# A change to a kernel

A Trainium2 kernel in Tile for eight cores. Each change is traced through the code before it is run; then its result is given, and at the end why.

## The inputs

From the reference program:

~~~python
D_MODEL = 2048
BATCH = 1
SEQ = 512
DEPTH = 1
MIX_WIDTH = D_MODEL
GROUP_WIDTH = MIX_WIDTH // 2
ML_HEADS = 4
ML_HEAD_DIM = GROUP_WIDTH // ML_HEADS
RET_HEADS = 4
RET_HEAD_DIM = GROUP_WIDTH // RET_HEADS
SB_HEADS = 16
SB_HEAD_DIM = D_MODEL // SB_HEADS
CHUNK = 128
Q_BLOCK = 128
CONV_WIDTH = 4
FFN_HIDDEN = -(-8 * D_MODEL // (3 * 256)) * 256
IN0_WIDTH = 8 * GROUP_WIDTH + 2 * ML_HEADS
ROPE_BASE = 10000.0
EPS = 1e-6
kernel_name = "hybrid_mlstm_retention_stickbreaking_block"
_drawn_inputs = setup_float32
def setup_float32(seed: int = 0) -> dict:
    key = jax.random.key(0)
    ks = jax.random.split(key, 24)
    f32 = jnp.float32
    dense = lambda k, fi, fo: jax.random.normal(k, (fi, fo), f32) * (fi ** -0.5)
    gain = lambda k, n: 1.0 + 0.02 * jax.random.normal(k, (n,), f32)
    b_gates0 = jnp.concatenate([
        0.1 * jax.random.normal(ks[3], (ML_HEADS,), f32),
        jnp.linspace(3.0, 6.0, ML_HEADS, dtype=f32) + 0.1 * jax.random.normal(ks[4], (ML_HEADS,), f32),
    ])
    return {
        "x": jax.random.normal(ks[0], (BATCH, SEQ, D_MODEL), f32),
        "norm_mix0": gain(ks[1], D_MODEL),
        "w_in0": dense(ks[2], D_MODEL, IN0_WIDTH),
        "b_gates0": b_gates0,
        "w_conv0": jax.random.normal(ks[5], (CONV_WIDTH, 2 * GROUP_WIDTH), f32) * (CONV_WIDTH ** -0.5),
        "g_ml0": gain(ks[6], GROUP_WIDTH),
        "g_ret0": gain(ks[7], GROUP_WIDTH),
        "w_out0": dense(ks[8], MIX_WIDTH, D_MODEL),
        "norm_ffn0": gain(ks[9], D_MODEL),
        "w_gu0": dense(ks[10], D_MODEL, 2 * FFN_HIDDEN),
        "w_down0": dense(ks[11], FFN_HIDDEN, D_MODEL),
        "norm_mix1": gain(ks[12], D_MODEL),
        "w_qkv1": dense(ks[13], D_MODEL, 3 * D_MODEL),
        "w_out1": dense(ks[14], D_MODEL, D_MODEL),
        "norm_ffn1": gain(ks[15], D_MODEL),
        "w_gu1": dense(ks[16], D_MODEL, 2 * FFN_HIDDEN),
        "w_down1": dense(ks[17], FFN_HIDDEN, D_MODEL),
        "final_norm": gain(ks[18], D_MODEL),
    }
def setup_float32(seed=0):
    import zlib
    import numpy as np
    out = dict(_drawn_inputs(seed))
    spreads = {}
    factors = {'g_ml0': 7.412, 'g_ret0': 7.071, 'norm_ffn0': 4.227, 'final_norm': 2.843}
    for name, (base, spread) in spreads.items():
        noise = np.random.default_rng([zlib.crc32(name.encode()), seed]).standard_normal(out[name].shape)
        drawn = base * np.exp(spread * noise) if base else spread * noise
        out[name] = __import__('jax').numpy.asarray(drawn.astype(out[name].dtype))
    for name, factor in factors.items():
        out[name] = (out[name] * factor).astype(out[name].dtype)
    return out
def setup_inputs():
    return {k: jnp.asarray(v).astype(jnp.bfloat16) for k, v in setup_float32(0).items()}
~~~

## The kernel

This version passes the check below.

~~~python
import numpy as np
from concourse import mybir
import concourse.bass as bass
BF = mybir.dt.bfloat16
F32 = mybir.dt.float32
ALL8 = [list(range(8))]
ACT = mybir.ActivationFunctionType
OP = mybir.AluOpType
EPS = 1e-6
PSUM = bass.MemoryType.PSUM
D, S, GW, FH = 2048, 512, 1024, 5632
KT = D // 128
T = 256
MAIN = 640
def input_shard_spec():
    s = ("core_a", "core_b", "hbm")
    return {
        "x": (None, None, s),
        "norm_mix0": (s,),
        "w_out0": (None, s),
        "w_down0": (None, s),
        "norm_ffn0": (s,),
        "final_norm": (s,),
    }
def _tables():
    import ml_dtypes
    i = np.arange(128)
    ident = np.eye(128, dtype=np.float32)
    tri = (i[:, None] <= i[None, :]).astype(np.float32)
    big = np.where(i[:, None] > i[None, :], 1e30, 0.0).astype(np.float32)
    pc = np.zeros((8, 32), np.float32)
    for c in range(8):
        f = 1.0 if c < 4 else 0.0
        h = c % 4
        pc[c, 0] = 0.5 * f
        pc[c, 1] = 30.0 * (1 - f)
        pc[c, 2] = f
        pc[c, 3] = 1 - f
        pc[c, 4] = (1 - f) * np.log(1.0 - 2.0 ** (-5.0 - 2.0 * h))
        pc[c, 5] = (1 - f) / 256.0
        if f:
            pc[c, 6 + h] = 1.0
            pc[c, 14 + 4 + h] = 1.0
        pc[c, 22] = c % 2
        pc[c, 23] = 1 - c % 2
        pc[c, 27] = 1 - f
    pc = np.repeat(pc[:, None, :], 128, axis=1).reshape(8 * 128, 32)
    inv = 10000.0 ** (-np.arange(0, 256, 2, dtype=np.float64) / 256)
    ang = inv[:, None] * np.arange(S)[None, :]
    rope = np.zeros((2, 128, 2, S), np.float32)
    rope[0, :, 0] = 1.0
    rope[1, :, 0] = np.cos(ang)
    rope[1, :, 1] = np.sin(ang)
    rope = np.repeat(rope[:, None], 4, axis=1).reshape(8 * 128, 2 * S)
    return big.astype(ml_dtypes.bfloat16), np.ascontiguousarray(pc), rope.astype(ml_dtypes.bfloat16), np.concatenate([ident, tri], axis=1).astype(ml_dtypes.bfloat16)
def kernel(tc, ins, outs):
    nc = tc.nc
    V, A, PE, G, SP = nc.vector, nc.scalar, nc.tensor, nc.gpsimd, nc.sync
    pid = nc.partition_id()
    big_np, pc_np, rope_np, identb_np = _tables()
    identb_d = nc.inline_tensor(identb_np, name="identb_tab")
    big_d = nc.inline_tensor(big_np, name="big_tab")
    pc_d = nc.inline_tensor(pc_np, name="percore_tab")
    rope_d = nc.inline_tensor(rope_np, name="rope_tab")
    hidx = pid % 4
    wbase = pid * 256 + (pid // 4) * 3072
    x = ins["x"][0]
    w_conv0 = ins["w_conv0"]
    w_in, w_gu, w_dn, w_o = ins["w_in0"], ins["w_gu0"], ins["w_down0"], ins["w_out0"]
    from contextlib import ExitStack
    es = ExitStack()
    with es:
        P = es.enter_context(tc.tile_pool(name="persist", bufs=1))
        PS = es.enter_context(tc.tile_pool(name="psum", bufs=2, space=PSUM))
        early = ExitStack()
        E_ = early.enter_context(tc.tile_pool(name="early", bufs=1))
        W = early.enter_context(tc.tile_pool(name="work", bufs=1))
        def psA():
            return PS.tile([128, 512], F32, name="psA", tag="A", bufs=3)
        def psT(dt=F32, shape=None):
            return PS.tile(shape or [128, 512], dt, name="psT", tag="T", bufs=2)
        def psN():
            return PS.tile([128, 512], F32, name="psN", tag="N", bufs=1)
        def psM():
            return PS.tile([128, 512], F32, name="psM", tag="M", bufs=2)
        warm = P.tile([128, 1], F32, name="warm")
        V.memset(warm[:], 0.0)
        A.activation(warm[:], warm[:], ACT.Tanh)
        win = [P.tile([128, KT, 256], BF, name=f"win{j}") for j in range(4)]
        def load_win(j, c0, c1, eng=SP):
            step = KT // 4
            for c in range(c0, c1):
                eng.dma_start(
                    out=win[j][:, c * step:(c + 1) * step, 0:256],
                    in_=w_in[c * step * 128:(c + 1) * step * 128, bass.ds(wbase + j * 1024, 256)].rearrange("(k p) c -> p k c", p=128))
        idtri = P.tile([128, 256], BF, name="idtri")
        identb = idtri[:, 0:128]
        xown = E_.tile([128, 4, 256], BF, name="xown")
        rows0 = E_.tile([2, 128], BF, name="rows0")
        def load_xown(t0, t1):
            SP.dma_start(out=xown[:, t0:t1, :], in_=x[t0 * 128:t1 * 128, :].rearrange("(t p) c -> p t c", p=128))
        with tc.high_priority():
            load_xown(0, 1)
            SP.dma_start(out=idtri[:], in_=identb_d[:, :])
            SP.dma_start(out=rows0[:], in_=ins["norm_mix0"].rearrange("(k p) -> k p", p=128))
            load_xown(1, 2)
            load_xown(2, 4)
        wgo = E_.tile([128, 2, 8], BF, name="wgo")
        with tc.high_priority():
            load_win(0, 0, 1, A)
            A.dma_start(out=wgo[:], in_=w_in[bass.ds(pid * 256, 256), 8192:8200].rearrange("(m p) c -> p m c", p=128))
            load_win(0, 1, 2, A)
        rows = E_.tile([32, 128], BF, name="rows")
        V.memset(rows[:], 0.0)
        bigb = P.tile([128, 128], BF, name="bigb")
        pc = P.tile([128, 32], F32, name="pc")
        bg = P.tile([128, 8], BF, name="bg")
        wz = P.tile([128, 512], BF, name="wz")
        V.memset(wz[:], 0.0)
        wps = PS.tile([128, 512], F32, name="psM", tag="M", bufs=2)
        for _ in range(4):
            PE.matmul(wps[:], wz[:, 0:128], wz[:], start=True, stop=True)
        PE.matmul(wps[:, 0:256], wz[:, 0:128], wz[:, 0:256], start=True, stop=True)
        rope = E_.tile([128, 2, S], BF, name="rope")
        def load_rest():
            gate_on(win[0][:, KT // 2, 0:1], xs0[0][:, 0, 0:1])
            load_win(0, 2, 4)
            gate_on(rows[0:2, 0:1], xs0[0][0:2, 0, 0:1])
            for qk_ in range(2):
                A.dma_start(out=rows[qk_ * 8:qk_ * 8 + 8, :],
                            in_=w_conv0[:, bass.ds(hidx * 256 + qk_ * 1024, 256)].rearrange("j (k p) -> j k p", p=128))
            A.dma_start(out=pc[:], in_=pc_d[bass.ds(pid * 128, 128), :])
            load_win(1, 0, 4)
            SP.dma_start(out=bg[:], in_=ins["b_gates0"].rearrange("(o c) -> o c", o=1).to_broadcast([128, 8]))
            SP.dma_start(out=rows[16:18, :], in_=ins["norm_ffn0"].rearrange("(k p) -> k p", p=128))
            A.dma_start(out=rows[18:20, :], in_=ins["g_ml0"][bass.ds(hidx * 256, 256)].rearrange("(k p) -> k p", p=128))
            A.dma_start(out=rows[20:22, :], in_=ins["g_ret0"][bass.ds(hidx * 256, 256)].rearrange("(k p) -> k p", p=128))
            SP.dma_start(out=bigb[:], in_=big_d[:, :])
            load_win(2, 0, 4)
            load_win(3, 0, 1)
            SP.dma_start(out=rope[:].rearrange("p a s -> p (a s)"), in_=rope_d[bass.ds(pid * 128, 128), :])
            load_win(3, 1, 4)
        gfin = P.tile([128, 256], BF, name="gfin")
        wo = E_.tile([128, KT, 256], BF, name="wo")
        CH = ((0, 2), (2, 3))
        wgc = [[P.tile([128, KT, n * 128], BF, name=f"wg{c}_{g}") for g in range(2)] for c, (i0, n) in enumerate(CH)]
        def load_wg(c, g, q):
            i0, n = CH[c]
            SP.dma_start(out=wgc[c][g][:, q * 8:(q + 1) * 8, :],
                         in_=w_gu[q * 1024:(q + 1) * 1024, bass.ds(pid * MAIN + i0 * 128 + g * FH, n * 128)].rearrange("(k p) c -> p k c", p=128))
        WDJ = (2, 0, 1)
        wtl = [win[3][:].rearrange("p k c -> p (k c)")[:, g * 2048:(g + 1) * 2048].rearrange("p (k c) -> p k c", c=128) for g in range(2)]
        def wd(kk):
            return win[WDJ[kk // KT]][:, kk % KT, :]
        def load_wd(q):
            n = min(KT, 44 - q * KT)
            SP.dma_start(out=win[WDJ[q]][:, 0:n, :], in_=w_dn[q * KT * 128:(q * KT + n) * 128, :].rearrange("(k p) c -> p k c", p=128))
        def load_wtl():
            for g in range(2):
                SP.dma_start(out=wtl[g], in_=w_gu[:, bass.ds((pid // 2) * 128 + 5120 + g * FH, 128)].rearrange("(k p) c -> p k c", p=128))
        big = bigb[:]
        trif = P.tile([128, 128], F32, name="trif")
        tri = trif[:]
        identf = P.tile([128, 128], F32, name="identf")
        onesf = P.tile([128, 128], F32, name="onesf")
        V.memset(onesf[:], 1.0)
        ident, ones = identf[:], onesf[:]
        ones128 = P.tile([128, 128], BF, name="ones128")
        V.memset(ones128[:], 1.0)
        onesb = P.tile([128, 1], BF, name="onesb")
        V.memset(onesb[:], 1.0)
        ones256 = E_.tile([128, 1], BF, name="ones256")
        V.memset(ones256[:], 1.0 / 256.0)
        gmix_ps = psT(BF, [128, 1024])
        PE.transpose(gmix_ps[:, 0:2], rows0[:], idtri[0:2, 0:2])
        gmix = E_.tile([128, 2], F32, name="gmix")
        V.tensor_copy(gmix[:], gmix_ps[:, 0:2])
        cw = E_.tile([128, 4, 4], F32, name="cw")
        dg = E_.tile([128, 4, 2, 128], BF, name="dg")
        prm2 = P.tile([128, 24], F32, name="prm2")
        gffn = prm2[:, 16:18]
        gh1 = P.tile([128, 2], F32, name="gh1")
        gh2 = P.tile([128, 2], F32, name="gh2")
        def dgs():
            for j in range(4):
                for i in range(2):
                    G.tensor_scalar(dg[:, j, i, :], identb, cw[:, j, 2 + i:3 + i], None, OP.mult)
        def params2():
            dgs()
            V.tensor_scalar(gh1[:], prm2[:, 18:20], pc[:, 2:3], 0.5, OP.mult, OP.mult)
            V.tensor_scalar(gh2[:], prm2[:, 20:22], pc[:, 3:4], 0.5, OP.mult, OP.mult)
        def params():
            pp = psT(BF, [128, 1024])
            PE.transpose(pp[:, 0:32], rows[:], idtri[0:32, 0:32])
            V.tensor_copy(prm2[:, 0:22], pp[:, 0:22])
            V.tensor_scalar(cw[:].rearrange("p j (q e) -> p j q e", q=2), prm2[:, 0:16].rearrange("p (q j e) -> p j q e", q=2, j=4), pc[:, 2:3], None, OP.mult)
            V.tensor_scalar(cw[:, 3, :], cw[:, 3, :], pc[:, 27:28], None, OP.add)
        xs1 = [E_.tile([128, 2, 128], BF, name=f"xs1_{t}") for t in range(2)]
        xs0 = [E_.tile([128, 2, 128], BF, name=f"xs0_{t}") for t in range(2)]
        xT0 = [E_.tile([128, 8, 2, 128], BF, name=f"xT0_{t}") for t in range(2)]
        xT1 = [E_.tile([128, 8, 2, 128], BF, name=f"xT1_{t}") for t in range(2)]
        sg = E_.tile([128, 4, 9], F32, name="sg")
        sga = E_.tile([128, 8, 36], F32, name="sga")
        pre = E_.tile([128, 4, 3 + S], BF, name="pre")
        V.memset(pre[:, :, 0:3], 0.0)
        qk = E_.tile([128, 2, 2, S], BF, name="qk")
        vt = E_.tile([128, 4, 256], BF, name="vt")
        rstd = P.tile([128, 4], F32, name="rstd")
        rstd16 = P.tile([128, 4], BF, name="rstd16")
        lf = E_.tile([128, 4], F32, name="lf")
        lfs = E_.tile([128, 4], F32, name="lfs")
        zrow = E_.tile([128, 1], F32, name="zrow")
        V.memset(zrow[:], 0.0)
        V.memset(lfs[:, 0:1], 0.0)
        cc_ = E_.tile([128, 4], F32, name="ccol")
        Mx = E_.tile([128, S], F32, name="Mx")
        x1T = P.tile([128, 2, S], BF, name="x1T")
        xres = E_.tile([128, 2, S], BF, name="xres")
        xrg = E_.tile([128, 2, S], BF, name="xrg")
        ysend = [E_.tile([128, 2, T], BF, name=f"ysend{h}") for h in range(2)]
        yall = [E_.tile([128, 8, 2, T], BF, name=f"yall{h}") for h in range(2)]
        hsend = [P.tile([128, 2, T], BF, name=f"hsend{h}") for h in range(2)]
        hall = [P.tile([128, 8, 2, T], BF, name=f"hall{h}") for h in range(2)]
        ssend = [E_.tile([128, 2], F32, name=f"ssend{h}") for h in range(2)]
        sall = [P.tile([128, 8, 2], F32, name=f"sall{h}") for h in range(2)]
        r2 = [P.tile([128, T], F32, name=f"r2_{h}") for h in range(2)]
        epsc = P.tile([128, 1], F32, name="epsc")
        V.memset(epsc[:], EPS)
        negh = P.tile([128, 1], F32, name="negh")
        V.memset(negh[:], -0.5)
        def bcast_prep(cols):
            hi = P.tile([128, 2], BF, name="bchi", bufs=3)
            lo = P.tile([128, 2], BF, name="bclo", bufs=3)
            V.tensor_copy(hi[:], cols)
            V.tensor_tensor(lo[:], cols, hi[:], OP.subtract)
            return hi, lo
        def bcast_rows(dst_ps, hilo):
            for j in range(2):
                for u, part in enumerate(hilo):
                    PE.matmul(dst_ps[:, j * 128:(j + 1) * 128], part[:, j:j + 1].to_broadcast([128, 128]), identb, start=(j == 0 and u == 0), stop=(u == len(hilo) - 1), skip_group_check=True)
        cst = {}
        def own_xT(h):
            if h == 0:
                pts = [PS.tile([128, 4, 256], BF, name="psA", tag="A", bufs=3) for _ in range(2)]
                for tt in range(2):
                    for m in range(2):
                        PE.transpose(pts[tt][:, 0, m * 128:(m + 1) * 128], xown[:, tt, m * 128:(m + 1) * 128], identb)
                for tt in range(2):
                    for m in range(2):
                        V.tensor_scalar(xs0[tt][:, m, :], pts[tt][:, 0, m * 128:(m + 1) * 128], gmix[:, m:m + 1], None, OP.mult)
                    if tt == 0:
                        cst["xs0"] = nc.cur_bb.bb.instructions[-1]
                for tt in range(2):
                    A.activation(xres[:, :, tt * 128:(tt + 1) * 128], pts[tt][:, 0, :].rearrange("p (m t) -> p m t", m=2), ACT.Copy)
                return
            pt = psT(BF, [128, 4, 256])
            for tt in range(2):
                for m in range(2):
                    PE.transpose(pt[:, tt, m * 128:(m + 1) * 128], xown[:, 2 + tt, m * 128:(m + 1) * 128], identb)
            for tt in range(2):
                for m in range(2):
                    V.tensor_scalar(xs1[tt][:, m, :], pt[:, tt, m * 128:(m + 1) * 128], gmix[:, m:m + 1], None, OP.mult)
            for tt in range(2):
                A.activation(xres[:, :, T + tt * 128:T + (tt + 1) * 128], pt[:, tt, :].rearrange("p (m t) -> p m t", m=2), ACT.Copy)
        def xcols(h, k, tt):
            return (xT0, xT1)[h][tt][:, k // 2, k % 2, :]
        def own_gates():
            gp = psM()
            for g in range(4):
                for m in range(2):
                    PE.matmul(gp[:, g * 8:(g + 1) * 8], (xs0, xs1)[g // 2][g % 2][:, m, :], wgo[:, m, :], start=(m == 0), stop=(m == 1))
            V.tensor_copy(sg[:, :, 0:8], gp[:, 0:32].rearrange("p (g c) -> p g c", c=8))
        def own_ss():
            for t in range(4):
                sq = W.tile([128, 256], BF, name="sqx", bufs=2)
                V.scalar_tensor_tensor(sq[:], xown[:, t, :], 1.0 / D, xown[:, t, :], OP.mult, OP.mult, accum_out=sg[:, t, 8:9])
        def stats_x():
            gs = E_.tile([128, 4, 9], F32, name="gs")
            V.reduce_sum(gs[:].rearrange("p g c -> p (g c)"), sga[:].rearrange("p r c -> p c r"), axis=mybir.AxisListType.X)
            G.tensor_scalar(rstd[:].unsqueeze(2), gs[:, :, 8:9], EPS, None, OP.add)
            G.tensor_tensor(rstd[:], rstd[:], negh[:].to_broadcast([128, 4]), OP.pow)
            G.tensor_copy(rstd16[:], rstd[:])
            cst["gs"] = gs
        def rb_x_prep(h):
            cst["rbp", h] = (rstd16[:, 2 * h:2 * h + 2],)
        def rb_x(h):
            rb_ps = psM()
            bcast_rows(rb_ps, cst["rbp", h])
            rb = W.tile([128, T], F32, name="rb", bufs=2)
            A.activation(rb[:], rb_ps[:, 0:T], ACT.Copy)
            cst["rb", h] = rb
        def proj_T(h, j):
            ps = psA()
            if h == 0 and j == 0:
                for kc, tt in ((0, 0), (1, 0), (0, 1), (1, 1), (2, 0), (2, 1), (3, 0), (3, 1)):
                    for k in range(4 * kc, 4 * kc + 4):
                        for e in range(2):
                            PE.matmul(ps[:, e * T + tt * 128:e * T + (tt + 1) * 128], win[j][:, k, e * 128:(e + 1) * 128], xcols(h, k, tt),
                                      start=(k == 0 and e == 0 and tt == 0), stop=(k == KT - 1), skip_group_check=True)
                        if k % 2 == 1 and not (k == KT - 1 and tt == 1):
                            yield
            else:
                for k in range(KT):
                    for e in range(2):
                        for tt in range(2):
                            PE.matmul(ps[:, e * T + tt * 128:e * T + (tt + 1) * 128], win[j][:, k, e * 128:(e + 1) * 128], xcols(h, k, tt),
                                      start=(k == 0 and e == 0 and tt == 0), stop=(k == KT - 1), skip_group_check=True)
                    if k < KT - 1:
                        yield
            if h == 0 and j == 0:
                cst["q0"] = ps
            else:
                evac_T(h, j, ps)
            yield
        def evac_T(h, j, ps):
            ps3 = ps[:].rearrange("p (e t) -> p e t", e=2)
            rb3 = cst["rb", h][:].unsqueeze(1).to_broadcast([128, 2, T])
            if j < 2:
                V.tensor_tensor(pre[:, 2 * j:2 * j + 2, 3 + h * T:3 + (h + 1) * T], ps3, rb3, OP.mult)
            else:
                og = W.tile([128, 2, T], BF, name="og")
                V.tensor_tensor(og[:], ps3, rb3, OP.mult)
                cst["og", h] = og
                ogate(h)
        def qk_chain(h, j):
            ts_ = slice(h * T, (h + 1) * T)
            o0 = h * T
            th = W.tile([128, 2, T], BF, name="th", tag="big", bufs=5)
            if h == 0 and j == 1:
                cps = psT()
                acc = cps[:].rearrange("p (e t) -> p e t", e=2)
                for e in range(2):
                    for t in range(4):
                        PE.matmul(acc[:, e, :], dg[:, t, e, :], pre[:, 2 * j + e, o0 + t:o0 + t + T], start=(e == 0 and t == 0), stop=(t == 3), skip_group_check=True)
            else:
                acc_t = W.tile([128, 2, T], BF, name="acc", tag="big", bufs=5)
                acc = acc_t[:]
                for e in range(2):
                    i = 2 * j + e
                    V.tensor_scalar(acc[:, e, :], pre[:, i, o0 + 3:o0 + 3 + T], cw[:, 3, i:i + 1], None, OP.mult)
                    for t in range(3):
                        V.scalar_tensor_tensor(acc[:, e, :], pre[:, i, o0 + t:o0 + t + T], cw[:, t, i:i + 1], acc[:, e, :], OP.mult, OP.add)
            A.activation(th[:], acc, ACT.Tanh, bias=pc[:, 1:2], scale=pc[:, 0:1])
            qs = W.tile([128, 2, T], BF, name="qs", tag="big", bufs=5)
            V.scalar_tensor_tensor(qs[:], th[:], 1.0, acc, OP.add, OP.mult)
            ra = W.tile([128, 2, T], BF, name="ra", tag="big", bufs=5)
            rs = W.tile([128, 2, T], BF, name="rs", tag="big", bufs=5)
            V.tensor_tensor(ra[:], qs[:], rope[:, 0, ts_].unsqueeze(1).to_broadcast([128, 2, T]), OP.mult)
            V.tensor_tensor(rs[:], qs[:], rope[:, 1, ts_].unsqueeze(1).to_broadcast([128, 2, T]), OP.mult)
            V.tensor_tensor(qk[:, j, 0, ts_], ra[:, 0, :], rs[:, 1, :], OP.subtract)
            V.tensor_tensor(qk[:, j, 1, ts_], ra[:, 1, :], rs[:, 0, :], OP.add)
        def proj_v(h):
            for tt in range(2):
                g = 2 * h + tt
                ps = psA()
                for k in range(KT):
                    PE.matmul(ps[:, 0:256], xcols(h, k, tt), win[2][:, k, :], start=(k == 0), stop=(k == KT - 1))
                    if k % 2 == 1 and k < KT - 1:
                        yield
                vs = W.tile([128, 256], F32, name="vs", bufs=2)
                vm = W.tile([128, 1], F32, name="vm", bufs=2)
                A.activation(vs[:], ps[:, 0:256], ACT.Copy, scale=rstd[:, g:g + 1], accum_out=vm[:])
                G.tensor_scalar(vm[:], vm[:], pc[:, 5:6], -1.0, OP.mult, OP.mult)
                A.activation(vt[:, g, :], vs[:], ACT.Identity, bias=vm[:])
                yield
        def gates_a():
            gall = W.tile([128, 4, 8], F32, name="gall")
            V.tensor_tensor(gall[:], cst["gs"][:, :, 0:8], rstd[:].unsqueeze(2).to_broadcast([128, 4, 8]), OP.mult)
            V.tensor_tensor(gall[:], gall[:], bg[:].unsqueeze(1).to_broadcast([128, 4, 8]), OP.add)
            prod = W.tile([128, 2, 4, 8], F32, name="gprod")
            for u in range(2):
                V.tensor_tensor(prod[:, u], gall[:], pc[:, 6 + 8 * u:14 + 8 * u].unsqueeze(1).to_broadcast([128, 4, 8]), OP.mult)
            igf = E_.tile([128, 2, 4], F32, name="igf")
            V.reduce_sum(igf[:], prod[:], axis=mybir.AxisListType.X)
            f2 = igf[:, 1, :]
            cst["ig"] = igf[:, 0, :]
            ab = W.tile([128, 4], F32, name="ab")
            V.scalar_tensor_tensor(ab[:], f2, -1.0, f2, OP.mult, OP.max)
            ex = W.tile([128, 4], F32, name="ex")
            A.activation(ex[:], ab[:], ACT.Exp, scale=-1.0)
            ln = W.tile([128, 4], F32, name="ln")
            A.activation(ln[:], ex[:], ACT.Ln, bias=1.0)
            ls = W.tile([128, 4], F32, name="ls")
            V.scalar_tensor_tensor(ls[:], f2, 0.0, ln[:], OP.min, OP.subtract)
            V.tensor_scalar(lf[:], ls[:], pc[:, 2:3], pc[:, 4:5], OP.mult, OP.add)
            for g in range(3):
                V.tensor_tensor(lfs[:, g + 1:g + 2], lfs[:, g:g + 1], lf[:, g:g + 1], OP.add)
        def gates_b():
            bcol = psM()
            PE.matmul(bcol[:, 0:4], tri, lf[:], start=True, stop=False)
            PE.matmul(bcol[:, 0:4], ones, lfs[:], start=False, stop=True)
            V.tensor_tensor(cc_[:], cst["ig"], bcol[:, 0:4], OP.subtract)
            bcol_s = W.tile([128, 4], F32, name="bcol_s")
            V.tensor_copy(bcol_s[:], bcol[:, 0:4])
            cst["bcol"] = bcol_s
            cst["ccp"] = [bcast_prep(cc_[:, 2 * h:2 * h + 2]) for h in range(2)]
        def gates_c():
            crow = psM()
            for h in range(2):
                bcast_rows(crow[:, h * T:(h + 1) * T], cst["ccp"][h])
            V.tensor_tensor_scan(Mx[:], crow[:], zrow[:].to_broadcast([128, S]), 0.0, OP.max, OP.max)
            mcol = W.tile([128, 4], F32, name="mcol")
            for g in range(4):
                mj = W.tile([128, 128], F32, name="mj")
                V.scalar_tensor_tensor(mj[:], Mx[:, g * 128:(g + 1) * 128], 1.0, ident, OP.mult, OP.mult, accum_out=mcol[:, g:g + 1])
            emin = E_.tile([128, 4], F32, name="emin")
            V.tensor_tensor(emin[:], cst["bcol"][:], mcol[:], OP.add)
            A.activation(emin[:], emin[:], ACT.Exp, scale=-1.0)
            cst["emin_t"] = emin
        def gates_d(h):
            ts_ = slice(h * T, (h + 1) * T)
            dms = []
            for i in range(2 * h + 2):
                off = max(0, (i - 2 * h)) * 128
                w_ = T - off
                Dm = W.tile([128, T], BF, name="Dm", bufs=6)
                if i >= 2 * h:
                    t0 = h * T + off
                    mm = W.tile([128, 128], F32, name="mm", bufs=2)
                    G.tensor_tensor(mm[:], Mx[:, t0:t0 + 128], big, OP.add)
                    A.activation(Dm[:, off:off + 128], mm[:], ACT.Exp, bias=cc_[:, i:i + 1], scale=-1.0)
                    if w_ > 128:
                        A.activation(Dm[:, off + 128:T], Mx[:, t0 + 128:(h + 1) * T], ACT.Exp, bias=cc_[:, i:i + 1], scale=-1.0)
                else:
                    A.activation(Dm[:], Mx[:, ts_], ACT.Exp, bias=cc_[:, i:i + 1], scale=-1.0)
                dms.append((Dm, off))
            cst["dm", h] = dms
            cst["emin", h] = cst["emin_t"][:, 2 * h:2 * h + 2]
        def ogate(h):
            og = cst["og", h]
            tho = W.tile([128, 2, T], BF, name="tho")
            A.activation(tho[:], og[:], ACT.Tanh, scale=0.5)
            lin = W.tile([128, 2, T], BF, name="lin")
            for e in range(2):
                G.tensor_scalar(lin[:, e, :], og[:, e, :], gh2[:, e:e + 1], gh1[:, e:e + 1], OP.mult, OP.add)
            gt = W.tile([128, 2, T], BF, name="gt")
            V.scalar_tensor_tensor(gt[:], tho[:], 1.0, lin[:], OP.add, OP.mult)
            cst["gt", h] = gt
        def scores(h, i):
            Dm, off = cst["dm", h][i]
            sc = psT()
            for e in range(2):
                PE.matmul(sc[:, off:T], qk[:, 1, e, i * 128:(i + 1) * 128], qk[:, 0, e, h * T + off:(h + 1) * T], start=(e == 0), stop=(e == 1))
            wt = W.tile([128, T], BF, name="wt", bufs=2)
            V.scalar_tensor_tensor(wt[:, off:T], sc[:, off:T], 1.0 / 64.0, Dm[:, off:T], OP.mult, OP.mult)
            cst["wt", h, i] = wt
        def nums(h, i):
            n_s = 2 * h + 2
            off = cst["dm", h][i][1]
            wt = cst["wt", h, i]
            if i == 0:
                cst["num", h] = psN()
                cst["den", h] = psM()
            num, den = cst["num", h], cst["den", h]
            for e in range(2):
                PE.matmul(num[:, e * T + off:(e + 1) * T], vt[:, i, e * 128:(e + 1) * 128], wt[:, off:T], start=(i == 0 and e == 0), stop=(i == n_s - 1), skip_group_check=True)
            for tt in range(off // 128, 2):
                PE.matmul(den[:, tt:tt + 1], wt[:, tt * 128:(tt + 1) * 128], onesb[:, 0:1], start=(i == 0 and tt == 0), stop=(i == n_s - 1), skip_group_check=True)
        def hnorm_a(h):
            num, den, emin = cst["num", h], cst["den", h], cst["emin", h]
            dn = W.tile([128, 2], F32, name="dn")
            A.activation(dn[:], den[:, 0:2], ACT.Abs, scale=pc[:, 2:3])
            V.tensor_tensor(dn[:], dn[:], emin, OP.max)
            V.tensor_tensor(dn[:], dn[:], dn[:], OP.mult)
            sq = W.tile([128, 2, T], BF, name="sqh")
            A.activation(sq[:].rearrange("p e t -> p (e t)"), num[:], ACT.Square)
            hg = W.tile([128, 2, T], F32, name="hg", tag="hcg", bufs=1)
            V.tensor_tensor(hg[:], num[:].rearrange("p (e t) -> p e t", e=2), cst["gt", h][:], OP.mult)
            cst["hn", h] = (dn, sq, hg)
        def hnorm_b(h):
            dn, sq, hg = cst["hn", h]
            ms = psM()
            for tt in range(2):
                for e in range(2):
                    PE.matmul(ms[:, tt:tt + 1], sq[:, e, tt * 128:(tt + 1) * 128], ones256[:, 0:1], start=(e == 0), stop=(e == 1))
            t1 = W.tile([128, 2], F32, name="t1")
            V.scalar_tensor_tensor(t1[:], dn[:], EPS, ms[:, 0:2], OP.mult, OP.add)
            t16 = W.tile([128, 2], BF, name="t16")
            G.tensor_tensor(t16[:], t1[:], negh[:].to_broadcast([128, 2]), OP.pow)
            cst["t1", h] = (t16[:],)
        def hnorm_c(h):
            t1b = psM()
            bcast_rows(t1b, cst["t1", h])
            hg = cst["hn", h][2]
            V.tensor_tensor(ysend[h][:], hg[:], t1b[:, 0:T].unsqueeze(1).to_broadcast([128, 2, T]), OP.mult)
        def wout(h):
            ts_ = slice(h * T, (h + 1) * T)
            ps = psA()
            for k in range(KT):
                for m in range(2):
                    PE.matmul(ps[:, m * T:(m + 1) * T], wo[:, k, m * 128:(m + 1) * 128], yall[h][:, k // 2, k % 2, :], start=(k == 0 and m == 0), stop=(k == KT - 1), skip_group_check=True)
            for m in range(2):
                V.scalar_tensor_tensor(hsend[h][:, m, :], ps[:, m * T:(m + 1) * T], gffn[:, m:m + 1], xrg[:, m, ts_], OP.mult, OP.add)
            cst["hs_i"] = nc.cur_bb.bb.instructions[-1]
            V.tensor_tensor(x1T[:, :, ts_], ps[:].rearrange("p (m t) -> p m t", m=2), xres[:, :, ts_], OP.add)
            sq = W.tile([128, 2, T], BF, name="sq1")
            A.activation(sq[:], x1T[:, :, ts_], ACT.Square, scale=float(D) ** -0.5)
            cst["sq1", h] = sq
        def res_g():
            for m in range(2):
                G.tensor_scalar(xrg[:, m, :], xres[:, m, :], gffn[:, m:m + 1], None, OP.mult)
        def wout_st(h):
            sq = cst["sq1", h]
            st = psM()
            for tt in range(2):
                for m in range(2):
                    PE.matmul(st[:, tt:tt + 1], sq[:, m, tt * 128:(tt + 1) * 128], onesb[:, 0:1], start=(m == 0), stop=(m == 1))
            V.tensor_copy(ssend[h][:], st[:, 0:2])
        def ffn_stats(h):
            s2 = P.tile([128, 2], F32, name="s2")
            sa = sall[h]
            s4 = P.tile([128, 4, 2], F32, name="s4")
            G.tensor_tensor(s4[:], sa[:, 0:4, :], sa[:, 4:8, :], OP.add)
            G.tensor_tensor(s4[:, 0:2, :], s4[:, 0:2, :], s4[:, 2:4, :], OP.add)
            G.tensor_tensor(s2[:], s4[:, 0, :], s4[:, 1, :], OP.add)
            s16 = P.tile([128, 2], BF, name="s16", bufs=2)
            G.tensor_scalar(s2[:], s2[:], EPS, None, OP.add)
            G.tensor_tensor(s16[:], s2[:], negh[:].to_broadcast([128, 2]), OP.pow)
            cst["s2p", h] = (s16[:],)
        def ffn_r2(h):
            ps = psM()
            bcast_rows(ps, cst["s2p", h])
            V.tensor_copy(r2[h][:], ps[:, 0:T])
            held, cst["hold"] = cst.get("hold") or (), None
            for a in held:
                glu(*a)
        def glu(ps, rrow, dst):
            a = P.tile([128, 2, T], BF, name="gu", bufs=2)
            V.tensor_tensor(a[:], ps[:].rearrange("p (g t) -> p g t", g=2), rrow.unsqueeze(1).to_broadcast([128, 2, T]), OP.mult)
            th = P.tile([128, T], BF, name="guth", bufs=2)
            A.activation(th[:], a[:, 0, :], ACT.Tanh, scale=0.5)
            s_ = P.tile([128, T], BF, name="gus", bufs=2)
            V.scalar_tensor_tensor(s_[:], th[:], 1.0, a[:, 0, :], OP.add, OP.mult)
            V.scalar_tensor_tensor(dst, s_[:], 0.5, a[:, 1, :], OP.mult, OP.mult)
        def up_tile(wgl, c0, hx, rrow, dst):
            ps = psA()
            for g in range(2):
                for k in range(KT):
                    PE.matmul(ps[:, g * T:(g + 1) * T], wgl[g][:, k, c0:c0 + 128], hx[:, k // 2, k % 2, :], start=(k == 0), stop=(k == KT - 1))
                    if k % 2 == 1 and not (g == 1 and k == KT - 1):
                        yield
            if cst.get("hold") is not None:
                cst["hold"].append((ps, rrow, dst))
            else:
                glu(ps, rrow, dst)
            yield
        def gate_on(dst, src):
            V.tensor_copy(dst, src)
        REP = "R p f -> S p R f"
        flat = lambda t: t[:].rearrange("p a b -> p (a b)")
        flat8 = lambda t: t[:].rearrange("p r a b -> p r (a b)")
        with tc.collective(replica_groups=ALL8, shared_outs=[t[:] for t in (*xT0, *xT1, sga, *yall, *hall, *sall)], sems=11) as cc:
            def exch(n, out, src, dst):
                cc.remote_dma_broadcast_einops(out, src, remote_sem=cc.sems[n], repeat=REP)
                cc.wait_inc(cc.sems[n], 16, acquire=[dst[:]])
            es1 = ExitStack()
            es1.enter_context(tc.manual_schedule(engines={mybir.EngineType.SP, mybir.EngineType.PE, mybir.EngineType.Pool}))
            own_xT(0)
            for tt in range(2):
                exch(9 * tt, flat8(xT0[tt]), flat(xs0[tt]), xT0[tt])
            load_rest()
            wps2 = psM()
            for _ in range(4):
                PE.matmul(wps2[:], wz[:, 0:128], wz[:], start=True, stop=True)
            own_xT(1)
            A.activation(identf[:], identb, ACT.Copy)
            A.activation(trif[:], idtri[:, 128:256], ACT.Copy)
            for _ in range(1):
                PE.matmul(wps2[:], wz[:, 0:128], wz[:], start=True, stop=True)
            with tc.issue_after(cst["xs0"]):
                own_ss()
            own_gates()
            exch(1, sga[:], sg[:].rearrange("p g c -> p (g c)"), sga)
            for _ in range(0):
                PE.matmul(wps2[:], wz[:, 0:128], wz[:], start=True, stop=True)
            with tc.high_priority():
                stats_x()
                rb_x_prep(0)
            def send_x1():
                exch(2, flat8(xT1[0]), flat(xs1[0]), xT1[0])
                exch(10, flat8(xT1[1]), flat(xs1[1]), xT1[1])
                gate_on(wo[:, 0, 0:1], pre[:, 0, 3:4])
                SP.dma_start(out=wo[:], in_=w_o[:, :].rearrange("(k p) c -> p k c", p=128))
                for g in range(2):
                    for q in range(2):
                        load_wg(0, g, q)
                SP.dma_start(out=gfin[:], in_=ins["final_norm"].rearrange("(o c) -> o c", o=1).to_broadcast([128, 256]))
                load_wg(1, 0, 0)
            def load_wg1():
                gate_on(wgc[1][1][:, 0, 0:1], pre[:, 0, 3 + T:4 + T])
                load_wg(1, 1, 0)
                gate_on(wgc[1][0][:, 8, 0:1], pre[:, 0, 3 + T:4 + T])
                load_wg(1, 0, 1)
            def send_y(h):
                hnorm_c(h)
                exch(3 + 3 * h, flat8(yall[h]), flat(ysend[h]), yall[h])
                if h == 1:
                    gate_on(win[1][:, 0, 0:1], ysend[1][:, 0, 0:1])
                    load_wd(2)
            def send_h(h):
                wout(h)
                exch(4 + 3 * h, flat8(hall[h]), flat(hsend[h]), hall[h])
            def send_s(h):
                wout_st(h)
                exch(5 + 3 * h, sall[h][:], ssend[h][:], sall[h])
                if h == 0:
                    gate_on(wgc[1][1][:, 8, 0:1], ssend[0][:, 0:1])
                    load_wg(1, 1, 1)
                    for q in range(2):
                        gate_on(win[WDJ[q]][:, 0, 0:1], ssend[0][:, 0:1])
                        load_wd(q)
                else:
                    gate_on(win[3][:, 0, 0:1], ssend[1][:, 0:1])
                    load_wtl()
                ffn_stats(h)
            def hp(f, *a):
                with tc.high_priority():
                    f(*a)
            def after(i, f, *a):
                with tc.issue_after(i):
                    f(*a)
            hs0 = []
            cst["hold"] = []
            def up_main(h, i, out):
                send = P.tile([128, T], BF, name="hs", bufs=11)
                out.append(send)
                c = 0 if i < CH[1][0] else 1
                return up_tile(wgc[c], (i - CH[c][0]) * 128, hall[h], r2[h][:], send[:])
            def stream():
                for h in range(2):
                    if h == 0:
                        yield from proj_T(0, 0)
                        yield from proj_T(0, 1)
                    yield from proj_v(h)
                    if h == 1:
                        yield from proj_T(1, 0)
                        yield from proj_T(1, 1)
                    yield from proj_T(h, 3)
                for i in range(5):
                    yield from up_main(0, i, hs0)
            events = {
                21: lambda: (hp(rb_x, 0), hp(evac_T, 0, 0, cst["q0"]), gates_a(), rb_x_prep(1)),
                24: lambda: (params(), params2(), send_x1()),
                27: lambda: qk_chain(0, 0),
                44: lambda: gates_b(),
                49: lambda: qk_chain(0, 1),
                51: lambda: (hp(gates_c), gates_d(0), res_g()),
                60: lambda: rb_x(1),
                68: lambda: (scores(0, 0), scores(0, 1)),
                77: lambda: (nums(0, 0), nums(0, 1), hp(hnorm_a, 0)),
                83: lambda: (hp(hnorm_b, 0), gates_d(1)),
                91: lambda: hp(send_y, 0),
                99: lambda: (load_wg1(), qk_chain(1, 0)),
                111: lambda: hp(send_h, 0),
                113: lambda: after(cst["hs_i"], qk_chain, 1, 1),
                121: lambda: send_s(0),
                143: lambda: (scores(1, 0), scores(1, 1)),
                147: lambda: (nums(1, 0), scores(1, 2)),
                150: lambda: (nums(1, 1), scores(1, 3)),
                153: lambda: (nums(1, 2), nums(1, 3), hp(hnorm_a, 1)),
                158: lambda: hp(hnorm_b, 1),
                167: lambda: (hp(send_y, 1)),
                170: lambda: ffn_r2(0),
                190: lambda: hp(send_h, 1),
                200: lambda: send_s(1),
            }
            n = 0
            for n, _ in enumerate(stream(), 1):
                if n in events:
                    events.pop(n)()
            assert not events, (n, events.keys())
            es1.close()
        early.close()
        L = es.enter_context(tc.tile_pool(name="late", bufs=1))
        W = es.enter_context(tc.tile_pool(name="work2", bufs=2))
        hid = [[L.tile([128, 8, T], BF, name=f"hid{h}_{i}") for i in range(5)] for h in range(2)]
        hidt = L.tile([128, 8, T], BF, name="hidt")
        W3 = (192, 64)
        fin = [[L.tile([128, 8, w], BF, name=f"fin{g}_{w}") for w in W3] for g in range(4)]
        fss = [L.tile([128, 8, len(W3)], F32, name=f"fss{t}") for t in range(4)]
        with tc.collective(replica_groups=ALL8, shared_outs=[t[:] for t in (*hid[0], *hid[1], hidt, *fin[0], *fin[1], *fin[2], *fin[3], *fss)], sems=11) as cc:
            def send_hid(h, i, send):
                cc.remote_dma_broadcast_einops(hid[h][i][:], send[:], remote_sem=cc.sems[h], repeat=REP)
                if i == 4:
                    cc.wait_inc(cc.sems[h], 80, acquire=[hid[h][j][:] for j in range(5)])
            for i in range(5):
                send_hid(0, i, hs0[i])
            hs1 = []
            ht = L.tile([128, 8, 2, T], BF, name="ht")
            rt = L.tile([128, T], F32, name="rt")
            def mix_tail():
                V.tensor_scalar(flat8(ht), flat8(hall[0]), pc[:, 23:24], None, OP.mult)
                V.scalar_tensor_tensor(flat8(ht), flat8(hall[1]), pc[:, 22:23], flat8(ht), OP.mult, OP.add)
                cst["ht_i"] = nc.cur_bb.bb.instructions[-1]
            def mix_r2():
                V.tensor_scalar(rt[:], r2[0][:], pc[:, 23:24], None, OP.mult)
                V.scalar_tensor_tensor(rt[:], r2[1][:], pc[:, 22:23], rt[:], OP.mult, OP.add)
            for i in range(5):
                for n, _ in enumerate(up_main(1, i, hs1)):
                    if i == 0 and n == 4:
                        mix_tail()
                    if i == 0 and n == 8:
                        with tc.issue_after(cst["ht_i"]):
                            ffn_r2(1)
                    if i == 0 and n == 10:
                        mix_r2()
                send_hid(1, i, hs1[i])
                if i == 2:
                    send = P.tile([128, T], BF, name="hs", bufs=11)
                    for _ in up_tile(wtl, 0, ht, rt[:], send[:]):
                        pass
                    cc.remote_dma_broadcast_einops(hidt[:], send[:], remote_sem=cc.sems[2], repeat=REP)
                    cc.wait_inc(cc.sems[2], 16, acquire=[hidt[:]])
            out_v = outs[0][0]
            es2 = ExitStack()
            es2.enter_context(tc.manual_schedule(engines={mybir.EngineType.PE, mybir.EngineType.DVE, mybir.EngineType.Activation, mybir.EngineType.SP}))
            def bc2(n, dst, src):
                cc.remote_dma_broadcast_einops(dst[:], src, remote_sem=cc.sems[3 + n], repeat=REP)
            def down(g, mid):
                h, tt = g // 2, g % 2
                tk = slice(tt * 128, (tt + 1) * 128)
                ks = [(hid[h][i][:, R, tk], R * 5 + i) for i in range(4) for R in range(8)]
                ks += [(hidt[:, 2 * p + h, tk], 40 + p) for p in range(4)]
                ks += [(hid[h][4][:, R, tk], R * 5 + 4) for R in range(8)]
                sf = W.tile([128, len(W3)], F32, name="sf")
                c0 = 0
                for q, w in enumerate(W3):
                    ps = psA()
                    c1 = c0 + w
                    for m in range(2):
                        lo, hi = max(c0, m * 128), min(c1, m * 128 + 128)
                        if lo < hi:
                            PE.matmul(ps[:, lo - c0:hi - c0], x1T[:, m, g * 128:(g + 1) * 128], idtri[:, lo - m * 128:hi - m * 128],
                                      start=(lo == c0), stop=False, skip_group_check=True)
                    for n, (lh, kk) in enumerate(ks):
                        PE.matmul(ps[:, 0:w], lh, wd(kk)[:, c0:c1], start=False, stop=(n == len(ks) - 1), skip_group_check=True)
                    if q == 0:
                        mid()
                    fs = W.tile([128, w], BF, name=f"fs{w}")
                    jk = W.tile([128, w], BF, name=f"jk{w}")
                    if q == 0:
                        V.tensor_tensor(fs[:], ps[:, 0:w], gfin[:, c0:c1], OP.mult)
                        bc2(2 * g, fin[g][q], fs[:])
                    A.activation(jk[:], ps[:, 0:w], ACT.Square, scale=float(D) ** -0.5, accum_out=sf[:, q:q + 1])
                    if q == 1:
                        bc2(2 * g + 1, fss[g], sf[:])
                        V.tensor_tensor(fs[:], ps[:, 0:w], gfin[:, c0:c1], OP.mult)
                        bc2(2 * g, fin[g][q], fs[:])
                    c0 = c1
                cc.wait_inc(cc.sems[4 + 2 * g], 16, acquire=[fss[g][:]])
                cc.wait_inc(cc.sems[3 + 2 * g], 32, acquire=[t[:] for t in fin[g]])
            def final(g):
                s1 = W.tile([128, 1], F32, name="s1")
                V.reduce_sum(s1[:], fss[g][:], axis=mybir.AxisListType.XY)
                A.activation(s1[:], s1[:], ACT.Sqrt, bias=epsc[:])
                V.reciprocal(s1[:], s1[:])
                ob = W.tile([128, 8, 256], BF, name="ob")
                for q, (r0, r1) in enumerate(((0, 4), (4, 8)) if g < 3 else ((0, 2), (2, 4), (4, 8))):
                    c0 = 0
                    for u, w in enumerate(W3):
                        dst, src = ob[:, r0:r1, c0:c0 + w], fin[g][u][:, r0:r1, :]
                        if q == 2 and u == 0:
                            A.activation(dst, src, ACT.Copy, scale=s1[:])
                        else:
                            V.tensor_scalar(dst, src, s1[:], None, OP.mult)
                        c0 += w
                    (A if q == 2 else SP).dma_start(out=out_v[g * 128:(g + 1) * 128, r0 * 256:r1 * 256], in_=ob[:, r0:r1, :].rearrange("p r c -> p (r c)"))
            for g in range(4):
                down(g, (lambda: final(g - 1)) if g else (lambda: None))
            final(3)
            es2.close()
~~~

## The check

Each version is built for the chip and then run in the instruction-level simulator with its race detector on. The run must end, and the outputs must be finite and agree with the reference within bounds. A version can fail by a data race, a semaphore race, a deadlock, NaN or inf, wrong values, a read of memory that it has not written, or a refusal by the build. The simulator fills memory that was never written with NaN and refuses most reads of bytes that still belong to an earlier tile. Tile gives a tile its slot at its first write; tiles of one tag take their slots in the order in which the code first writes them, while other ready work may be reordered; a deadlock over slots is found when the kernel is built.

## Change 1, to the kernel above

~~~diff
--- before.py
+++ after.py
@@ -176,17 +176,11 @@
         gmix = E_.tile([128, 2], F32, name="gmix")
         V.tensor_copy(gmix[:], gmix_ps[:, 0:2])
         cw = E_.tile([128, 4, 4], F32, name="cw")
-        dg = E_.tile([128, 4, 2, 128], BF, name="dg")
         prm2 = P.tile([128, 24], F32, name="prm2")
         gffn = prm2[:, 16:18]
         gh1 = P.tile([128, 2], F32, name="gh1")
         gh2 = P.tile([128, 2], F32, name="gh2")
-        def dgs():
-            for j in range(4):
-                for i in range(2):
-                    G.tensor_scalar(dg[:, j, i, :], identb, cw[:, j, 2 + i:3 + i], None, OP.mult)
         def params2():
-            dgs()
             V.tensor_scalar(gh1[:], prm2[:, 18:20], pc[:, 2:3], 0.5, OP.mult, OP.mult)
             V.tensor_scalar(gh2[:], prm2[:, 20:22], pc[:, 3:4], 0.5, OP.mult, OP.mult)
         def params():
@@ -326,20 +320,14 @@
             ts_ = slice(h * T, (h + 1) * T)
             o0 = h * T
             th = W.tile([128, 2, T], BF, name="th", tag="big", bufs=5)
-            if h == 0 and j == 1:
-                cps = psT()
-                acc = cps[:].rearrange("p (e t) -> p e t", e=2)
-                for e in range(2):
-                    for t in range(4):
-                        PE.matmul(acc[:, e, :], dg[:, t, e, :], pre[:, 2 * j + e, o0 + t:o0 + t + T], start=(e == 0 and t == 0), stop=(t == 3), skip_group_check=True)
-            else:
-                acc_t = W.tile([128, 2, T], BF, name="acc", tag="big", bufs=5)
-                acc = acc_t[:]
-                for e in range(2):
-                    i = 2 * j + e
-                    V.tensor_scalar(acc[:, e, :], pre[:, i, o0 + 3:o0 + 3 + T], cw[:, 3, i:i + 1], None, OP.mult)
-                    for t in range(3):
-                        V.scalar_tensor_tensor(acc[:, e, :], pre[:, i, o0 + t:o0 + t + T], cw[:, t, i:i + 1], acc[:, e, :], OP.mult, OP.add)
+            acc_t = W.tile([128, 2, T], BF, name="acc", tag="big", bufs=5)
+            acc = acc_t[:]
+            for e in range(2):
+                i = 2 * j + e
+                E = G if (h == 0 and j == 1 and e == 1) else V
+                E.tensor_scalar(acc[:, e, :], pre[:, i, o0 + 3:o0 + 3 + T], cw[:, 3, i:i + 1], None, OP.mult)
+                for t in range(3):
+                    E.scalar_tensor_tensor(acc[:, e, :], pre[:, i, o0 + t:o0 + t + T], cw[:, t, i:i + 1], acc[:, e, :], OP.mult, OP.add)
             A.activation(th[:], acc, ACT.Tanh, bias=pc[:, 1:2], scale=pc[:, 0:1])
             qs = W.tile([128, 2, T], BF, name="qs", tag="big", bufs=5)
             V.scalar_tensor_tensor(qs[:], th[:], 1.0, acc, OP.add, OP.mult)
~~~

### Trace

1. The diff, hunk by hunk.
 - Hunk 1a removes the tile `dg` ([128,4,2,128] BF, pool `early`, 2048 bytes per partition).
 - Hunk 1b removes `dgs()` and its call in `params2`, which is eight `G.tensor_scalar` instructions at event 24.
 - Hunk 2a removes the PE convolution branch for `(h, j) = (0, 1)`, which is one `psT()` tile of tag T and eight matmuls.
 - Hunk 2b makes every `qk_chain` call take `acc_t` from tag `big` (bufs=5, [128,2,256] BF).
 - Hunk 2c introduces `E = G if (h == 0 and j == 1 and e == 1) else V`. Four instructions of call (0,1) run on GpSimd: one `tensor_scalar` and three `scalar_tensor_tensor`, on `acc[:, 1, :]`, `pre[:, 3, ...]` and `cw[:, t, 3:4]`.

2. Does anything still read `dg`? Its only reader was the matmul `dg[:, t, e, :]` in the removed branch, and its only writer was `dgs`. Both are gone. `cw`, which fed it, is still written in `params()` by two V instructions. `params2` keeps the `gh1` and `gh2` writes. There are no dangling names, and the early pool shrinks by 2048 bytes. Closed.

3. Is the convolution the same sum? The old branch summed over t = 0..3 `cw[:, t, 2+e] * pre[:, 2+e, t:t+T]`. The new one has j=1, so i = 2 for e=0 and i = 3 for e=1. It writes `pre[:, i, 3:3+256] * cw[:, 3, i]`, then adds t=0 (`pre[:, i, 0:256]`), t=1 (`1:257`) and t=2 (`2:258`). The taps and weights match. The partial sums now round to bf16 four times instead of staying fp32 in PSUM. Calls (0,0), (1,0) and (1,1) already take exactly this arithmetic, so the error size is the one that three of the four chains carry. For retention cores, `cw` is 0 for t<3 and 1 for t=3 (`pc[:, 27:28]` added), so the sum is `pre` itself. No wrong value comes from this.

4. Who writes the bytes of `pre` that are read? Columns 0:3 come from `V.memset(pre[:, :, 0:3], 0.0)`. Columns 3:259 for rows 2 and 3 come from `evac_T(0, 1, ps)`, which writes `pre[:, 2:4, 3:259]`. `proj_T(0,0)` yields twice for each of eight (kc, tt) pairs, with the last mid-loop yield skipped and one final yield: 16. `proj_T(0,1)` yields 15+1 = 16, so `evac_T(0,1)` is traced at n=32. The chain is traced at n=49. The producer comes first in the code, and Tile puts a cross-engine wait from DVE to Pool. `cw` is traced at n=24. Closed.

5. Slots of tag `big`. First writes of one call come in the order acc, th, qs, ra, rs: five tiles for five slots. Call (0,0) takes slots 0 to 4. Call (0,1) now takes five more rather than four, so its acc takes the slot of (0,0)'s acc. That slot's last reader is `V.scalar_tensor_tensor(qs[:], th[:], 1.0, acc, ...)` of call (0,0), which needs only its own th. The first write of acc in (0,1) is the e=0 `V.tensor_scalar`; the e=1 Pool write joins the same tile. Call (0,1)'s th needs (0,0)'s th slot, released by the same qs instruction. ra and rs are released by the two `qk` writes of call (0,0). No tile waits on something later in its own chain. Closed.

6. Could the Pool order make a cycle? `manual_schedule` covers SP, PE and Pool, so Pool follows code order. Before the new four stand the Pool work of events up to 44, including the removed eight. After them come `gates_d(0)`'s `G.tensor_tensor(mm...)`, `res_g` and later `vm` work. The new instructions wait for `evac_T(0,1)`, which needs the matmuls up to n=32 and `cst["rb", 0]`, made at n=21 from `rstd16`, a Pool result earlier on the queue. Nothing they wait for stands behind them on Pool. The Act `th` then waits for Pool and V, both already satisfiable. No deadlock.

7. Does the removed psT tile disturb tag T? Tag T has two slots; `scores(0,0)` at n=68 now comes one position earlier in the rotation. Its predecessors, the `pt` of `own_xT(1)` and the `pp` of `params()`, have finished readers. PE loses eight matmuls and gains no wait. Closed.

8. Is there a race on `acc`? V writes bytes 0 to 511 of the tile's row and Pool writes 512 to 1023, which are disjoint. Act reads both with `A.activation(th[:], acc, ...)`, and Tile tracks both writers. Within Pool, each instruction reads `acc[:, 1, :]` that the previous one wrote. The Trainium skill's GPSIMD page warns only about partitions written by a different core, and here each core reads its own 16; Tile supplies the semaphores in any case. No race.

9. Are the new operands legal for Pool's memory? `pre`, `cw` and `acc_t` are all SBUF, so the rule that GpSimd cannot touch PSUM is kept. All start at partition 0, and the offsets are multiples of 2 bytes for bf16 and 4 for fp32.

10. Is the instruction itself available on Pool? `G.tensor_scalar` with a [P,1] pointer is used already (`lin`, `xrg`, the old `dgs`). `G.scalar_tensor_tensor` is new: every other call of that instruction in the file is on V. The file's other `G` calls are only `tensor_scalar`, `tensor_tensor` and `tensor_copy`. Two places split what one fused instruction would do. `ffn_stats` issues `G.tensor_scalar(s2[:], s2[:], EPS, None, OP.add)` and then `G.tensor_tensor(s16[:], s2[:], negh..., OP.pow)`. `stats_x` does the same for `rstd`. A legal `(s2 + EPS) pow negh` on Pool would be a single `scalar_tensor_tensor`. That shape fits an instruction that the chip's build does not accept on this engine. The Trainium skill names `tensor_tensor`, `iota`, `memset` and `tensor_copy` for GpSimd and describes `scalar_tensor_tensor` only among VectorE instructions; it does not say outright that Pool refuses it.

11. Weighing. Data flow, slots, ordering, memory and arithmetic all close: steps 3 to 9 give no fault. The one new kind of access is `E.scalar_tensor_tensor` with E = G, at t=0 of call (0,1). If the hardware rules bar it on Pool, the refusal comes at build time, before any run and on every schedule. The split pairs in step 10 make the refusal somewhat more likely than acceptance, without proving it. The forecast is a build refusal over an instruction that the Pool engine does not carry, with a pass as the alternative.

Verdict before the run: the build refuses it (chance of passing: 36 in 100).

### Result

The version was refused by the build.

~~~text
ValueError: I-569: Engine Pool is invalid for TensorScalarPtr instruction. Must be DVE. A scalar_tensor_tensor runs only on the Vector engine (DVE), and the compiler refuses the program. Use nc.vector.scalar_tensor_tensor
~~~

## Trying a fix

Steps 10 and 11 found this: the refused TensorScalarPtr on Pool is `E.scalar_tensor_tensor` with `E = G`, at t = 0, 1, 2 of call (0,1), e = 1. A repair keeps that half on Pool with `tensor_scalar` plus `tensor_tensor`. No other `G` line has it.

~~~diff
--- before.py
+++ after.py
@@ -328,5 +328,10 @@
                 E.tensor_scalar(acc[:, e, :], pre[:, i, o0 + 3:o0 + 3 + T], cw[:, 3, i:i + 1], None, OP.mult)
                 for t in range(3):
-                    E.scalar_tensor_tensor(acc[:, e, :], pre[:, i, o0 + t:o0 + t + T], cw[:, t, i:i + 1], acc[:, e, :], OP.mult, OP.add)
+                    if E is G:
+                        tap = W.tile([128, T], F32, name="tap")
+                        G.tensor_scalar(tap[:], pre[:, i, o0 + t:o0 + t + T], cw[:, t, i:i + 1], None, OP.mult)
+                        G.tensor_tensor(acc[:, e, :], acc[:, e, :], tap[:], OP.add)
+                    else:
+                        V.scalar_tensor_tensor(acc[:, e, :], pre[:, i, o0 + t:o0 + t + T], cw[:, t, i:i + 1], acc[:, e, :], OP.mult, OP.add)
             A.activation(th[:], acc, ACT.Tanh, bias=pc[:, 1:2], scale=pc[:, 0:1])
             qs = W.tile([128, 2, T], BF, name="qs", tag="big", bufs=5)
~~~

Pool then runs only instructions it runs elsewhere, mixed dtypes included (`mm`, `t16`). The fp32 `tap` costs 1024 bytes per partition against the 2048 freed with `dg`. Its single slot is released by the preceding Pool add, so no cycle arises, and the product is not rounded to bf16. What remains is a second fault hidden by the early refusal, in the `big` slots or the reordered DVE and Activation work; that seems unlikely. Chance of passing: 90 in 100.

The patched version passed the check.

The run confirms that the split form builds on Pool and passes; the patched version was not run on a chip. The patch cures the fault: the refused instruction is gone, and e = 1 of call (0,1) stays on Pool, as the change intended. It gives up the fused multiply-add there: three instructions become six, and `tap` takes 1024 bytes per partition. No other printed line needs mending.

## Why change 1 failed

The deciding rule comes from the message: a `scalar_tensor_tensor` runs only on the Vector engine, whatever its operands. `tensor_scalar` and `tensor_tensor` are not barred from Pool. Before the change these lines were protected because call (0, 1) used PE matmuls with `dg`, and every `scalar_tensor_tensor` was on `V`. Data flow and slots play no part in the refusal.

On a chip. The build refuses this version, so no program exists and nothing reaches a chip.

The trace in hindsight. The forecast was right, and step 10 decided it by singling out `G.scalar_tensor_tensor` as the only such call off `V`.

Step 6 has a false phrase: "Before the new four stand the Pool work of events up to 44, including the removed eight". The eight `dgs` instructions are deleted, so none stands on Pool; its conclusion of no cycle does not depend on them. Step 11 places the new call at t=0 only; it is issued at t = 0, 1 and 2.

Step 10 rested partly on a guess. The split pairs in `stats_x` and `ffn_stats` are weak evidence, since they could be split for other reasons. The message supplies the rule that the step lacked. The build stopped first, so the closures on slots, races and rounding were not run for the version as changed. The patched version keeps its five `big` tiles per call and its two writers of `acc`, and it passed; its Pool half keeps the products of the three later taps in fp32 in `tap`, and `acc` is still rounded to bf16 at each write.

To carry over. When a change moves an instruction to GpSimd through an engine variable, check each method called on that variable separately: here `tensor_scalar` was already used there, while `scalar_tensor_tensor` is accepted only on the Vector engine.
